# A change to a kernel

A Trainium2 kernel in Tile for eight cores. Each change is traced through the code before it is run; then its result is given, and at the end why.

## The inputs

From the reference program:

~~~python
D_MODEL = 1024
BATCH = 1
SEQ = 512
DEPTH = 2
CHUNK = 64
N_MEM = 256
D_MIX = D_MODEL
D_A = D_MIX // 2
D_B = D_MIX - D_A
HGRN_KDIM = 128
HGRN_HEADS = D_A // HGRN_KDIM
HGRN_VDIM = D_A // HGRN_HEADS
POOL_WINDOWS = (2, 4, 8, 16)
POOL_GROUPS = len(POOL_WINDOWS)
POOL_CH = D_B // POOL_GROUPS
D_IN = 4 * D_A + D_B
D_FF = ((8 * D_MODEL // 3) + 127) // 128 * 128
XA_HEADS = 4
XA_HEAD_DIM = D_MODEL // XA_HEADS
EPS = 1e-6
kernel_name = 'hymba_hgrn2_pool_macaron_memxattn'
_drawn_inputs = setup_float32
def setup_float32(seed: int = 0) -> dict:
    key = jax.random.key(0)
    ks = jax.random.split(key, 24)
    f32 = jnp.float32
    def nrm(k, shape, scale):
        return jax.random.normal(k, shape, f32) * scale
    def gain(k, shape):
        return 1.0 + 0.1 * jax.random.normal(k, shape, f32)
    L, D, F = DEPTH, D_MODEL, D_FF
    return {
        'x': nrm(ks[0], (BATCH, SEQ, D), 1.0),
        'mem': nrm(ks[1], (BATCH, N_MEM, D), 1.0),
        'ffn1_norm': gain(ks[2], (L, D)),
        'ffn1_w1': nrm(ks[3], (L, D, F), D ** -0.5),
        'ffn1_w3': nrm(ks[4], (L, D, F), D ** -0.5),
        'ffn1_w2': nrm(ks[5], (L, F, D), F ** -0.5),
        'mix_norm': gain(ks[6], (L, D)),
        'w_in': nrm(ks[7], (L, D, D_IN), D ** -0.5),
        'lb_logits': nrm(ks[8], (L, D_A), 1.0),
        'hgrn_norm': gain(ks[9], (L, D_A)),
        'pool_w': nrm(ks[10], (L, POOL_GROUPS, POOL_CH, POOL_CH), POOL_CH ** -0.5),
        'pool_scale': gain(ks[11], (L, D_B)),
        'w_out': nrm(ks[12], (L, D_MIX, D), D_MIX ** -0.5),
        'xa_norm': gain(ks[13], (L, D)),
        'mem_norm': gain(ks[14], (L, D)),
        'xa_wq': nrm(ks[15], (L, D, D), D ** -0.5),
        'xa_wkv': nrm(ks[16], (L, D, 2 * D), D ** -0.5),
        'xa_wo': nrm(ks[17], (L, D, D), D ** -0.5),
        'ffn2_norm': gain(ks[18], (L, D)),
        'ffn2_w1': nrm(ks[19], (L, D, F), D ** -0.5),
        'ffn2_w3': nrm(ks[20], (L, D, F), D ** -0.5),
        'ffn2_w2': nrm(ks[21], (L, F, D), F ** -0.5),
        'final_norm': gain(ks[22], (D,)),
    }
def setup_float32(seed=0):
    import zlib
    import numpy as np
    out = dict(_drawn_inputs(seed))
    spreads = {}
    factors = {'xa_norm': 4.622, 'mem_norm': 3.164}
    for name, (base, spread) in spreads.items():
        noise = np.random.default_rng([zlib.crc32(name.encode()), seed]).standard_normal(out[name].shape)
        drawn = base * np.exp(spread * noise) if base else spread * noise
        out[name] = __import__('jax').numpy.asarray(drawn.astype(out[name].dtype))
    for name, factor in factors.items():
        out[name] = (out[name] * factor).astype(out[name].dtype)
    return out
def setup_inputs():
    return {k: jnp.asarray(v).astype(jnp.bfloat16) for k, v in setup_float32(0).items()}
~~~

## The kernel

This version passes the check below.

~~~python
from contextlib import ExitStack
import numpy as np
import ml_dtypes
import concourse.bass as bass
from concourse import mybir
BF = mybir.dt.bfloat16
FH = mybir.dt.float16
I32 = mybir.dt.int32
F32 = mybir.dt.float32
ACTF = mybir.ActivationFunctionType
ALU = mybir.AluOpType
AX = mybir.AxisListType
GR = [list(range(8))]
CORES = ("core_a", "core_b", "hbm")
L = 2
EPS = 1e-6
TH = 256
TL = 32
FT = [(0, 128), (128, 128), (256, 96)]
def input_shard_spec():
    return {
        "ffn1_w1": (None, None, CORES),
        "ffn1_w3": (None, None, CORES),
        "ffn1_w2": (None, CORES, None),
        "ffn2_w1": (None, None, CORES),
        "ffn2_w3": (None, None, CORES),
        "ffn2_w2": (None, CORES, None),
    }
def _consts():
    s = np.arange(128)[:, None] % 32
    t = np.arange(32)[None, :]
    masks = np.zeros((128, 6, 32), np.float32)
    masks[:, 0] = s == t
    for j in range(5):
        masks[:, j + 1] = ((s >> (j + 1)) == (t >> (j + 1))) & (((s >> j) & 1) == 0) & (((t >> j) & 1) == 1)
    s = np.arange(128)[:, None]
    t = np.arange(128)[None, :]
    pool = np.zeros((4, 128, 3, 128), np.float32)
    for g, w in enumerate((2, 4, 8, 16)):
        d = t - s
        inside = (d >= 0) & (d < w)
        pool[g, :, 0] = inside / np.minimum(t + 1, w) - (s == t)
        pool[g, :, 1] = inside / w - (s == t)
        d = t + 128 - s
        pool[g, :, 2] = ((d >= 0) & (d < w)) / w
    cst = np.zeros((128, 5, 128), np.float32)
    cst[:, 0] = np.eye(128)
    cst[:, 1] = 1.0 / 1024
    cst[:, 2] = 1.0 / 128
    b = ml_dtypes.bfloat16
    rest = EPS
    for i in range(3):
        cst[i, 3] = np.float32(b(rest))
        rest -= float(b(rest))
        cst[i, 4] = 1.0
    return masks.astype(b), pool.astype(b), cst.astype(b)
class Emitter:
    def __init__(self):
        self.t = 0.0
        self.threads = []
        self.dma_t = 0.0
        self.pieces = []
        self.gate = None
        self.cur = None
        self.done = {}
    def add(self, gen, prio, at=0.0):
        self.threads.append([at, 1, prio, gen])
    def feed(self, lead):
        first = True
        while self.pieces and self.dma_t < self.t + lead and self.free(self.pieces[0]):
            self.one(first)
            first = False
    def free(self, p):
        return all(self.done.get(k, 0) >= n for k, n in p[3])
    def finish(self, key):
        self.done[key] = self.done.get(key, 0) + 1
    def one(self, gated):
        assert self.free(self.pieces[0]), self.pieces[0][2:]
        fn, dur, _, _ = self.pieces.pop(0)
        fn(self.gate if gated else None)
        self.dma_t = max(self.dma_t, self.t) + dur
    def need(self, label):
        last = max([i for i, p in enumerate(self.pieces) if p[2] == label], default=-1)
        for _ in range(last + 1):
            self.one(False)
    def run(self, lead):
        while self.threads:
            nxt = min(self.threads, key=lambda x: (x[0], x[1], x[2]))
            light = [x for x in self.threads if x[1] == 2 and x[0] <= self.t + 0.05]
            ready = [x for x in self.threads if x[1] != 2 and x[0] <= self.t + 0.05]
            if light:
                th = min(light, key=lambda x: (x[0], x[2]))
            elif ready:
                th = min(ready, key=lambda x: (x[1], x is not self.cur, x[2], x[0]))
            else:
                th = nxt
            if th[1] != 2:
                if th[0] > self.t + 0.8:
                    self.idle(th[0] - self.t - 0.5)
                self.t = max(self.t, th[0])
            self.feed(lead)
            alone = th[1] == 2
            if not alone:
                self.cur = th
            try:
                pe, lat, cls = next(th[3])
            except StopIteration:
                self.threads.remove(th)
                continue
            if alone:
                th[0] += lat
                if pe:
                    self.t = max(self.t, th[0] - lat) + pe
                    th[0] = self.t + lat
            else:
                self.t += pe
                th[0] = self.t + lat
            th[1] = cls
def kernel(tc, ins, outs):
    nc = tc.nc
    out = outs[0]
    ET = mybir.EngineType
    masks_np, pool_np, cst_np = _consts()
    masks_d = nc.inline_tensor(masks_np, name="hgrn_masks")
    pool_d = nc.inline_tensor(pool_np, name="pool_bands")
    cst_d = nc.inline_tensor(cst_np, name="cst_mats")
    with ExitStack() as es:
        P1 = es.enter_context(tc.sbuf_pool(name="p1", bufs=1))
        WF = es.enter_context(tc.sbuf_pool(name="wf", bufs=2))
        WM = es.enter_context(tc.sbuf_pool(name="wm", bufs=1))
        WO = es.enter_context(tc.sbuf_pool(name="wo", bufs=2))
        WK = es.enter_context(tc.sbuf_pool(name="wk", bufs=1))
        HGs = [es.enter_context(tc.sbuf_pool(name="hg%d" % h, bufs=1)) for h in range(2)]
        SCs = [es.enter_context(tc.sbuf_pool(name="sc%d" % h, bufs=3)) for h in range(2)]
        LVs = [es.enter_context(tc.sbuf_pool(name="lv%d" % h, bufs=3)) for h in range(2)]
        SP_ = es.enter_context(tc.sbuf_pool(name="sp", bufs=3))
        PS = es.enter_context(tc.psum_pool(name="ps", bufs=7))
        PW = es.enter_context(tc.psum_pool(name="pw", bufs=1))
        def big(h):
            return PS.tile([128, 512], F32, name="big", tag="ps")
        def sm(h, shape=(128, 256), dt=F32):
            return PS.tile(list(shape), dt, name="sm", tag="ps")
        E = Emitter()
        def mm(*a, **k):
            E.gate = nc.tensor.matmul(*a, **k)
            return E.gate
        warm = PW.tile([128, 512], F32, name="warm")
        wsrc = P1.tile([128, 256], BF, name="wsrc")
        nc.vector.memset(wsrc[:], 1.0)
        def keep_warm(idle):
            for _ in range(int(idle / 0.16)):
                nc.tensor.matmul(warm[:, 0:256], lhsT=wsrc[:, 0:128], rhs=wsrc[:], start=True, stop=True)
        E.idle = keep_warm
        pid = nc.sync.partition_id()
        head = pid // 2
        par = pid % 2
        hbuf = [[P1.tile([128, 8, 4, TL], FH, name="hb%d%d" % (h, i)) for i in range(2)] for h in range(2)]
        rbuf = [[P1.tile([128, 8, 128], FH, name="rb%d%d" % (h, i)) for i in range(2)] for h in range(2)]
        mbuf = [P1.tile([128, 8, 128], FH, name="mb%d" % h) for h in range(2)]
        SM = [P1.tile([128, 8, 256], FH, name="scm%d" % i) for i in range(4)]
        OM = [P1.tile([128, 8, 256], FH, name="oum%d" % i) for i in range(4)]
        X = [P1.tile([128, 8, TL], F32, name="x%d" % h) for h in range(2)]
        memn = P1.tile([128, 2, 1024], FH, name="memn")
        memT = P1.tile([128, 8, 256], FH, name="memT")
        fins = [memn[:].rearrange("p m (r d) -> p (m r) d", r=4), memT[:]]
        shared = fins + [t[:] for t in hbuf[0] + hbuf[1] + rbuf[0] + rbuf[1] + mbuf + SM + OM]
        cc = es.enter_context(tc.collective(replica_groups=GR, shared_outs=shared, sems=56))
        sems = list(cc.sems)
        es.enter_context(tc.manual_schedule(engines={ET.PE, ET.DVE, ET.Activation, ET.Pool, ET.SP}))
        def gather_many(dsts, srcs, gap):
            rv = sems.pop(0)
            n = 0
            for d, sr in zip(dsts, srcs):
                n += cc.remote_dma_broadcast_einops(d, sr, remote_sem=rv, repeat="R p f -> S p R f")
                E.dma_t = max(E.dma_t, E.t) + 1.456
                yield 0.0, gap, 0
            cc.wait_inc(rv, n, acquire=list(dsts))
        def exchange(dst, src, mode, dur=1.456):
            rv = sems.pop(0)
            if mode == "ag":
                i = cc.remote_dma_broadcast_einops(dst, src, remote_sem=rv, repeat="R p f -> S p R f")
            else:
                i = cc.remote_dma_broadcast_einops(dst, src, remote_sem=rv, rearrange="R p S f -> S p R f")
            cc.wait_inc(rv, i, acquire=[dst])
            E.dma_t = max(E.dma_t, E.t) + dur
        cst = P1.tile([128, 5, 128], BF, name="cst")
        gin = P1.tile([128, 128], BF, name="gin")
        gin2 = P1.tile([128, 128], BF, name="gin2")
        G = P1.tile([128, 128], F32, name="G")
        G2 = P1.tile([128, 128], F32, name="G2")
        F67 = [P1.tile([128, 2, 128], FH, name="f67%d" % h) for h in range(2)]
        for h in range(2):
            nc.gpsimd.memset(F67[h][:], 0.0)
        masks = P1.tile([128, 6, 32], BF, name="masks")
        bands = P1.tile([128, 3, 128], BF, name="bands")
        pw = P1.tile([128, L, 128], BF, name="pw")
        xin = WF.tile([64, 1024], BF, name="xin", tag="w2")
        mem_t = WF.tile([128, 2, 1024], BF, name="mem_t", tag="w1")
        msq = WF.tile([128, 1024], FH, name="msq", tag="w3")
        nc.vector.memset(gin[:], 0.0)
        nc.vector.memset(gin2[:], 0.0)
        for h in range(2):
            nc.sync.dma_start(out=xin[h * 32:(h + 1) * 32, :], in_=ins["x"][0, bass.ds(pid * 32 + h * 256, 32), :])
        nc.scalar.dma_start(out=cst[:], in_=cst_d[:, :, :])
        gcol = {}
        nc.scalar.dma_start(out=gin[0:16, :], in_=ins["ffn1_norm"][:, :].rearrange("l (k p) -> (l k) p", p=128))
        for l in range(L):
            gcol["ffn1_norm", l] = (G, l * 8)
        nc.sync.dma_start(out=mem_t[:], in_=ins["mem"][0].rearrange("(m p) d -> p m d", p=128))
        identb = cst[:, 0, :]
        ones_d = cst[:, 1, :]
        eps_l, eps_r = cst[0:3, 3, :], cst[0:3, 4, 0:TL]
        idh = P1.tile([128, 128], FH, name="idh")
        nc.vector.tensor_copy(idh[:], identb)
        ident = idh[:]
        def small_loads():
            r = 0
            for nm in ("mix_norm", "xa_norm", "mem_norm", "ffn2_norm"):
                nc.scalar.dma_start(out=gin2[r:r + 16, :], in_=ins[nm][:, :].rearrange("l (k p) -> (l k) p", p=128))
                for l in range(L):
                    gcol[nm, l] = (G2, r + l * 8)
                r += 16
            nc.scalar.dma_start(out=gin2[r:r + 8, :], in_=ins["final_norm"][:].rearrange("(k p) -> k p", p=128))
            gcol["final_norm", 0] = (G2, r)
            r += 8
            for nm in ("lb_logits", "hgrn_norm", "pool_scale"):
                nc.sync.dma_start(out=gin2[r:r + 2, :], in_=ins[nm][:, bass.ds(head * 128, 128)])
                for l in range(L):
                    gcol[nm, l] = (G2, r + l)
                r += 2
        def small_loads2():
            nc.sync.dma_start(out=masks[:], in_=masks_d[:, :, :])
            nc.sync.dma_start(out=bands[:], in_=pool_d[bass.ds(head, 1), :, :, :].rearrange("a p b c -> (a p) b c"))
            for l in range(L):
                nc.sync.dma_start(out=pw[:, l, :], in_=ins["pool_w"][l, bass.ds(head, 1), :, :].rearrange("a p b -> (a p) b"))
        def gain(nm, l):
            t, c = gcol[nm, l]
            return t[:, c:c + 8]
        def gscal(nm, l, k=0, n=1):
            t, c = gcol[nm, l]
            return t[:, c + k:c + k + n]
        W = {}
        def piece(label, dur, emit, after=()):
            def fn(gate):
                d = emit()
                if gate is not None:
                    tc.add_manual_dep(d.ins, gate.ins.name, mybir.DependencyInfo(mybir.DependencyClass.Sync, mybir.DependencyReason.DATA), reason="weight pacing")
            E.pieces.append((fn, dur, label, after))
        def get(label, make):
            if label not in W:
                W[label] = make()
            return W[label]
        def plan_ffn(pre, l):
            key = (pre, l)
            after = [((pre, 0), 2)] if l else []
            def make():
                return {"w1": WF.tile([128, 8, 352], BF, name="w1"), "w3": WF.tile([128, 8, 352], BF, name="w3"),
                        "w2": WF.tile([128, 3, 1024], BF, name="w2")}
            for n in ("w1", "w3"):
                for j in range(3):
                    k0, k1 = ((0, 3), (3, 6), (6, 8))[j]
                    def emit(n=n, k0=k0, k1=k1):
                        t = get(key, make)[n]
                        return nc.sync.dma_start(out=t[:, k0:k1, :], in_=ins[pre + "_" + n][l][k0 * 128:k1 * 128, :].rearrange("(k p) n -> p k n", p=128))
                    piece(key, 0.273 * (k1 - k0), emit, after)
            for j in range(3):
                def emit(j=j):
                    t = get(key, make)["w2"]
                    fm = FT[j][1]
                    return nc.sync.dma_start(out=t[0:fm, j, :], in_=ins[pre + "_w2"][l][j * 128:j * 128 + fm, :])
                piece((key, "w2"), 0.75, emit, after)
        def plan_wout(l):
            key = ("w_out", l)
            def emit(j):
                t = get(key, lambda: WO.tile([128, 2, 512], BF, name="w_out"))
                src = ins["w_out"][l].rearrange("(j r) n -> j r n", j=2)
                return nc.sync.dma_start(out=t[:, j, :], in_=src[j, bass.ds(head * 128, 128), bass.ds(par * 512, 512)])
            for j in range(2):
                piece(key, 0.4, lambda j=j: emit(j))
        def plan_kv(l):
            key = ("kv", l)
            after = [("mem", 1)] if l else []
            def emit(j, kh):
                t = get(key, lambda: WM.tile([128, 8, 2, 256], BF, name="wkv"))
                src = ins["xa_wkv"][l].rearrange("(k p) (j n) -> p k j n", p=128, j=2)
                return nc.sync.dma_start(out=t[:, kh * 4:kh * 4 + 4, j, :], in_=src[:, kh * 4:kh * 4 + 4, j, bass.ds(head * 256, 256)])
            def emit_q():
                t = get(("wqs", l), lambda: WM.tile([128, 4, 256], BF, name="wqs"))
                return nc.sync.dma_start(out=t[:], in_=ins["xa_wq"][l, bass.ds(par * 512, 512), bass.ds(head * 256, 256)].rearrange("(k p) n -> p k n", p=128))
            def emit_o():
                t = get(("wos", l), lambda: WM.tile([128, 2, 512], BF, name="wos"))
                return nc.sync.dma_start(out=t[:], in_=ins["xa_wo"][l, bass.ds(head * 256, 256), bass.ds(par * 512, 512)].rearrange("(k p) n -> p k n", p=128))
            for j in range(2):
                for kh in range(2):
                    piece(key, 0.76, lambda j=j, kh=kh: emit(j, kh), after)
            piece(("wqs", l), 0.8, emit_q, after)
            piece(("wos", l), 0.8, emit_o, after)
        def plan_win(l):
            for j in (1, 0, 2, 4, 3):
                for kh in range(2):
                    def emit(j=j, kh=kh):
                        t = get(("in", l), lambda: WK.tile([128, 8, 5, 128], BF, name="win"))
                        src = ins["w_in"][l].rearrange("(k p) (j n) -> p k j n", p=128, j=5)
                        return nc.sync.dma_start(out=t[:, kh * 4:kh * 4 + 4, j, :], in_=src[:, kh * 4:kh * 4 + 4, j, bass.ds(head * 128, 128)])
                    piece(("in", l), 0.73, emit, [(("in", 0), 2)] if l else [])
        def rsqrt(h, m, n, pe=0.0):
            y = HGs[h].tile([128, n], F32, name="rsy%d" % n)
            t = HGs[h].tile([128, n], F32, name="rst%d" % n)
            nc.vector.tensor_scalar(y[:].bitcast(I32), m.bitcast(I32), -0.5, float(0x5F3759DF), ALU.mult, ALU.add)
            yield pe, 0.23, 2
            nc.vector.tensor_tensor(t[:], y[:], y[:], ALU.mult)
            yield 0.0, 0.23, 2
            nc.vector.tensor_tensor(t[:], t[:], m, ALU.mult)
            yield 0.0, 0.23, 2
            nc.vector.scalar_tensor_tensor(t[:], t[:], -10.0 / 3, t[:], ALU.add, ALU.mult)
            yield 0.0, 0.23, 2
            nc.vector.scalar_tensor_tensor(y[:], t[:], 5.0, y[:], ALU.add, ALU.mult)
            yield 0.0, 0.23, 2
            return y
        def norm(h, g, res, parts=1):
            HG = HGs[h]
            sq = HG.tile([128, 8, TL], BF, name="sq")
            nc.scalar.activation(sq[:], X[h][:], ACTF.Square)
            xg = SCs[h].tile([128, 8, TL], F32, name="xg", tag="s")
            nc.vector.tensor_tensor(xg[:], X[h][:], g.unsqueeze(2).to_broadcast([128, 8, TL]), ALU.mult)
            yield 0.0, 0.5, 0
            ps = sm(h, (128, TL))
            mm(ps[:], lhsT=eps_l, rhs=eps_r, start=True, stop=False)
            for k in range(8):
                mm(ps[:], lhsT=ones_d, rhs=sq[:, k, :], start=False, stop=(k == 7))
            y = yield from rsqrt(h, ps[:], TL, 0.23)
            hn = HG.tile([128, 8, TL], FH, name="hn", tag="hn")
            for i in range(parts):
                k0, k1 = i * 8 // parts, (i + 1) * 8 // parts
                nc.vector.scalar_tensor_tensor(hn[:, k0:k1, :], xg[:, k0:k1, :], 0.375, y[:].unsqueeze(1).to_broadcast([128, k1 - k0, TL]), ALU.mult, ALU.mult)
            res.append(hn)
            if first_norm:
                first_norm.pop()
                if not first_norm:
                    keep_warm(4.0)
        first_norm = [0, 0]
        def gather(h, g):
            res = []
            yield from norm(h, g, res, 2)
            hn = res[0]
            for i in range(2):
                exchange(hbuf[h][i][:].rearrange("p r k t -> p r (k t)"), hn[:, i * 4:i * 4 + 4, :].rearrange("p k t -> p (k t)"), "ag", 0.73)
        def ffn(h, l, pre):
            HG, SC = HGs[h], SCs[h]
            yield from gather(h, gain(pre + "_norm", l))
            yield 0.0, 2.9, 1
            key = (pre, l)
            E.need(key)
            w = W[key]
            ha = hbuf[h]
            hid = HG.tile([128, 3, TH], FH, name="hid")
            def up(ps, wn, fi):
                f0, fm = FT[fi]
                for k in range(8):
                    mm(ps[0:fm, :], lhsT=w[wn][:, k, f0:f0 + fm], rhs=ha[k // 4][:, :, k % 4, :], start=(k == 0), stop=(k == 7))
            def tanh(ps, n, fm):
                th = SC.tile([128, n], F32, name="th", tag="s")
                nc.scalar.activation(th[0:fm, :], ps[0:fm, 0:n], ACTF.Tanh, scale=0.5)
                return th
            def gate(th, pa, pb, n, fm, dst):
                u = SC.tile([128, n], F32, name="u", tag="s")
                nc.vector.scalar_tensor_tensor(u[0:fm, :], th[0:fm, :], 1.0, pa[0:fm, 0:n], ALU.add, ALU.mult)
                nc.vector.tensor_tensor(dst, u[0:fm, :], pb[0:fm, 0:n], ALU.mult)
            pa, pb = big(h), big(h)
            for fi in range(2):
                up(pa[:, fi * 256:fi * 256 + 256], "w1", fi)
                yield 1.05, 0.0, 1
            th = tanh(pa, 512, 128)
            for fi in range(2):
                up(pb[:, fi * 256:fi * 256 + 256], "w3", fi)
                yield 1.05, 0.0, 1
            gate(th, pa, pb, 512, 128, hid[:, 0:2, :].rearrange("p f t -> p (f t)"))
            pa, pb = sm(h), sm(h)
            up(pa[:], "w1", 2)
            th = tanh(pa, 256, 96)
            yield 1.05, 0.0, 1
            up(pb[:], "w3", 2)
            gate(th, pa, pb, 256, 96, hid[0:96, 2, :])
            yield 1.05, 0.0, 1
            E.need((key, "w2"))
            snd = [HG.tile([128, 8, 4, TL], FH, name="snd%d" % i, tag="snd%d" % i) for i in range(2)]
            rb = rbuf[h]
            for mq in range(2):
                pss = [big(h) for _ in range(2)]
                for fi0, fi1 in ((0, 2), (2, 3)):
                    for pi in range(2):
                        for mi in range(2):
                            m = mq * 4 + pi * 2 + mi
                            for fi in range(fi0, fi1):
                                fm = FT[fi][1]
                                mm(pss[pi][:, mi * 256:(mi + 1) * 256], lhsT=w["w2"][0:fm, fi, m * 128:(m + 1) * 128], rhs=hid[0:fm, fi, :],
                                   start=(fi == 0 and mi == 0), stop=(fi == 2), skip_group_check=True)
                    if fi0 == 0:
                        yield 1.05, 0.0, 1
                for pi in range(2):
                    src = pss[pi][:].rearrange("p (m s t) -> p m s t", m=2, s=8)
                    dst = snd[mq][:, :, pi * 2:pi * 2 + 2, :].rearrange("p s m t -> p m s t")
                    if pi == 0:
                        nc.scalar.activation(dst, src, ACTF.Copy, scale=0.25)
                    else:
                        nc.vector.tensor_scalar(dst, src, 0.25, None, ALU.mult)
                exchange(rb[mq][:], snd[mq][:].rearrange("p s m t -> p s (m t)"), "a2a", 0.73)
                if mq == 0:
                    yield 0.53, 0.0, 1
            E.finish(key)
            yield 0.53, 2.6, 0
            for i in range(2):
                ps = sm(h, (128, 128))
                for s in range(8):
                    last = mm(ps[:], lhsT=ident, rhs=rb[i][:, s, :], start=(s == 0), stop=(s == 7))
                xv = X[h][:, i * 4:i * 4 + 4, :].rearrange("p k t -> p (k t)")
                nc.vector.tensor_tensor(xv, xv, ps[:], ALU.add)
            if pre == "ffn2" and l == 0:
                summed.append(last)
            yield 1.05, 0.45, 2
        summed = []
        st = {}
        def mixer(h, l):
            HG, SC, LV = HGs[h], SCs[h], LVs[h]
            yield from gather(h, gain("mix_norm", l))
            yield 0.0, 2.9, 1
            E.need(("in", l))
            win = W["in", l]
            ha = hbuf[h]
            def proj(ps, j):
                for k in range(8):
                    mm(ps, lhsT=win[:, k, j, :], rhs=ha[k // 4][:, :, k % 4, :], start=(k == 0), stop=(k == 7))
            fp, qp = sm(h), sm(h)
            proj(fp[:], 1)
            tz = SC.tile([128, TH], F32, name="tz", tag="s")
            nc.scalar.activation(tz[:], fp[:], ACTF.Tanh, scale=0.5)
            yield 1.05, 0.0, 1
            proj(qp[:], 0)
            f = HG.tile([128, TH], F32, name="f")
            nc.vector.tensor_scalar(f[:], tz[:], homlb[:, l:l + 1], flb[:, l:l + 1], ALU.mult, ALU.add)
            qk = LV.tile([128, 2, TH], FH, name="qk0", tag="qk")
            nc.vector.tensor_scalar(qk[:, 1, :], tz[:], -0.5, 0.5, ALU.mult, ALU.add)
            q0 = HG.tile([128, TH], FH, name="q0")
            nc.scalar.activation(q0[:], qp[:], ACTF.Copy, scale=omlb[:, l:l + 1])
            nc.vector.tensor_tensor(qk[:, 0, :], q0[:], f[:], ALU.mult)
            yield 1.05, 0.0, 1
            iu = big(h)
            proj(iu[:, 0:256], 2)
            yield 1.05, 0.0, 1
            proj(iu[:, 256:512], 4)
            iuT = HG.tile([128, 2, TH], FH, name="iuT")
            nc.scalar.activation(iuT[:].rearrange("p j t -> p (j t)"), iu[:], ACTF.Copy)
            tots = {0: f}
            qks = {0: qk}
            def total(lv):
                nb = TH >> lv
                tv = tots[lv - 1][:].rearrange("p (b two) -> p b two", two=2)
                tn = HG.tile([128, nb], F32, name="tot%d" % lv)
                nc.vector.tensor_tensor(tn[:], tv[:, :, 0], tv[:, :, 1], ALU.mult)
                tots[lv] = tn
            def level_update(lv):
                s = 1 << (lv - 1)
                nb = TH // (2 * s)
                old, new = qks[lv - 1], LV.tile([128, 2, TH], FH, name="qk%d" % lv, tag="qk")
                moved = [[512, 128], [256 - s, 2], [2 * s, nb], [1, s]]
                kept = [[512, 128], [256 + s, 2], [2 * s, nb], [1, s]]
                tot = tots[lv - 1]
                nc.vector.tensor_tensor(bass.AP(new[:].tensor, s, moved), bass.AP(old[:].tensor, s, moved),
                                        bass.AP(tot[:].tensor, 0, [[2 * nb, 128], [1, 2], [2, nb], [0, s]]), ALU.mult)
                nc.scalar.activation(bass.AP(new[:].tensor, 0, kept), bass.AP(old[:].tensor, 0, kept), ACTF.Copy)
                total(lv)
                qks[lv] = new
            level_update(1)
            yield 1.05, 0.0, 1
            gp = sm(h)
            proj(gp[:], 3)
            E.finish(("in", l))
            tg = SC.tile([128, TH], F32, name="tg", tag="s")
            nc.scalar.activation(tg[:], gp[:], ACTF.Tanh, scale=0.5)
            ivp = sm(h, (128, 2, 2, 128), FH)
            for c in range(2):
                for j in range(2):
                    nc.tensor.transpose(ivp[:, c, j, :], iuT[:, j, c * 128:(c + 1) * 128], ident)
            iuv = HG.tile([128, 2, 2, 128], FH, name="iuv")
            nc.vector.tensor_copy(iuv[:], ivp[:])
            sg = HG.tile([128, TH], F32, name="sg")
            nc.vector.scalar_tensor_tensor(sg[:], tg[:], 1.0, gp[:], ALU.add, ALU.mult)
            nc.gpsimd.tensor_scalar(sg[:], sg[:], ngh[:, l:l + 1], None, ALU.mult)
            yield 1.3, 0.5, 0
            am = HG.tile([128, 6, 2, 32], FH, name="am")
            G = sm(h, (128, 6, 2, 32))
            far = sm(h, (128, 320))
            def low(lv):
                kk = qks[max(lv - 1, 0)][:, 1, :]
                qq = q0[:] if lv == 0 else qks[lv - 1][:, 0, :]
                for c in range(2):
                    for b in range(4):
                        t0 = c * 128 + b * 32
                        mm(G[b * 32:b * 32 + 32, lv, c, :], lhsT=kk[:, t0:t0 + 32], rhs=qq[:, t0:t0 + 32], start=True, stop=True, tile_position=(0, b * 32))
            oT = HG.tile([128, TH], FH, name="oT")
            yT = HG.tile([128, TH], FH, name="yT")
            while h == 1 and ("u", l) not in st:
                yield 0.0, 0.3, 0
            pp = sm(h)
            for c in range(2):
                first = h == 0 and c == 0
                mm(pp[:, c * 128:(c + 1) * 128], lhsT=iuv[:, c, 1, :], rhs=bands[:, 0 if first else 1, :], start=True, stop=first)
                if not first:
                    prev = iuv[:, 0, 1, :] if c == 1 else st["u", l]
                    mm(pp[:, c * 128:(c + 1) * 128], lhsT=prev, rhs=bands[:, 2, :], start=False, stop=True)
            if h == 0:
                st["u", l] = iuv[:, 1, 1, :]
            pT = HG.tile([128, TH], FH, name="pT")
            nc.scalar.activation(pT[:], pp[:], ACTF.Copy)
            low(0)
            level_update(2)
            low(1)
            level_update(3)
            yield 0.55, 0.7, 0
            py = sm(h)
            mm(py[:], lhsT=pw[:, l, :], rhs=pT[:], start=True, stop=True)
            nc.scalar.activation(yT[:], py[:], ACTF.Copy, scale=gscal("pool_scale", l))
            low(2)
            level_update(4)
            low(3)
            level_update(5)
            yield 0.5, 0.85, 0
            low(4)
            level_update(6)
            low(5)
            nc.vector.tensor_tensor(am[:], G[:], masks[:].unsqueeze(2).to_broadcast([128, 6, 2, 32]), ALU.mult)
            k5, q5 = qks[5][:, 1, :], qks[5][:, 0, :]
            for c in range(2):
                for b in (0, 2):
                    t0 = c * 128 + b * 32
                    mm(far[b * 32:b * 32 + 32, 256 + c * 32:288 + c * 32], lhsT=k5[:, t0:t0 + 32], rhs=q5[:, t0 + 32:t0 + 64],
                       start=True, stop=True, tile_position=(0, b * 32))
            level_update(7)
            yield 0.4, 0.95, 0
            k6, q6 = qks[6][:, 1, :], qks[6][:, 0, :]
            for c in range(2):
                mm(far[0:64, 128 + c * 64:192 + c * 64], lhsT=k6[:, c * 128:c * 128 + 64], rhs=q6[:, c * 128 + 64:c * 128 + 128],
                   start=True, stop=True, tile_position=(0, 0))
            level_update(8)
            k7, q7 = qks[7][:, 1, :], qks[7][:, 0, :]
            q8, k8 = qks[8][:, 0, :], qks[8][:, 1, :]
            yield 0.1, 0.65, 0
            mm(far[:, 0:128], lhsT=k7[:, 0:128], rhs=q7[:, 128:256], start=True, stop=True)
            f8 = HG.tile([128, 128], FH, name="f8")
            fz = F67[h]
            nc.scalar.activation(f8[:], far[:, 0:128], ACTF.Copy)
            nc.vector.tensor_copy(fz[0:64, :, 64:128], far[0:64, 128:256].rearrange("p (c t) -> p c t", c=2))
            for b in (0, 2):
                nc.vector.tensor_copy(fz[b * 32:b * 32 + 32, :, b * 32 + 32:b * 32 + 64], far[b * 32:b * 32 + 32, 256:320].rearrange("p (c t) -> p c t", c=2))
            yield 0.1, 0.65, 0
            while h == 1 and ("S", l) not in st:
                yield 0.0, 0.3, 0
            op = sm(h)
            for c in range(2):
                cs = slice(c * 128, c * 128 + 128)
                if h == 1:
                    mm(op[:, cs], lhsT=q8[:, cs], rhs=st["S", l][:], start=(c == 0), stop=False, skip_group_check=True)
                for lv in range(6):
                    for b in range(4):
                        p = slice(b * 32, b * 32 + 32)
                        mm(op[p, cs], lhsT=am[p, lv, c, :], rhs=iuv[p, c, 0, :], start=(lv == 0 and c == 0 and h == 0),
                           stop=False, tile_position=(b * 32, b * 32), skip_group_check=True)
                mm(op[:, cs], lhsT=fz[:, c, :], rhs=iuv[:, c, 0, :], start=False, stop=(c == 0), skip_group_check=True)
                if c == 1:
                    mm(op[:, cs], lhsT=f8[:], rhs=iuv[:, 0, 0, :], start=False, stop=True, skip_group_check=True)
            osq = HG.tile([128, TH], FH, name="osq")
            oss = HG.tile([128, 4], F32, name="oss")
            for c in range(2):
                nc.scalar.activation(osq[:, c * 128:(c + 1) * 128], op[:, c * 128:(c + 1) * 128], ACTF.Square, accum_out=oss[:, c:c + 1])
            yield 1.1, 0.65, 2
            nc.vector.tensor_scalar(oss[:, 2:4], oss[:, 0:2], 1.0 / 128, EPS, ALU.mult, ALU.add)
            yield 0.0, 0.23, 2
            orr = yield from rsqrt(h, oss[:, 2:4], 2)
            on = HG.tile([128, TH], FH, name="on")
            for c in range(2):
                nc.vector.tensor_scalar(on[:, c * 128:(c + 1) * 128], op[:, c * 128:(c + 1) * 128], orr[:, c:c + 1], 0.375, ALU.mult, ALU.mult)
            yield 0.0, 0.5, 0
            otp = sm(h, (128, TH), FH)
            for c in range(2):
                nc.tensor.transpose(otp[:, c * 128:(c + 1) * 128], on[:, c * 128:(c + 1) * 128], ident)
            nc.vector.tensor_tensor(oT[:], otp[:], sg[:], ALU.mult)
            yield 0.13, 0.6, 0
            E.need(("w_out", l))
            wo = W["w_out", l]
            snd = HG.tile([128, 8, 4, TL], FH, name="sndm", tag="snd0")
            for pi in range(2):
                ps = big(h)
                for mi in range(2):
                    m = pi * 2 + mi
                    for j, src in ((1, yT), (0, oT)):
                        mm(ps[:, mi * 256:(mi + 1) * 256], lhsT=wo[:, j, m * 128:(m + 1) * 128], rhs=src[:], start=(j == 1), stop=(j == 0))
                src = ps[:].rearrange("p (m s t) -> p m s t", m=2, s=8)
                dst = snd[:, :, pi * 2:pi * 2 + 2, :].rearrange("p s m t -> p m s t")
                if pi == 0:
                    nc.scalar.activation(dst, src, ACTF.Copy)
                else:
                    nc.vector.tensor_copy(dst, src)
            E.finish(("w_out", l))
            mb = mbuf[h]
            exchange(mb[:], snd[:].rearrange("p s m t -> p s (m t)"), "a2a", 0.73)
            if h == 0:
                yield 1.05, 0.0, 1
                kt_ps = sm(h, (128, 2, 128), FH)
                for c in range(2):
                    nc.tensor.transpose(kt_ps[:, c, :], k8[:, c * 128:(c + 1) * 128], ident)
                kt = HG.tile([128, 2, 128], FH, name="kt")
                nc.scalar.activation(kt[:], kt_ps[:], ACTF.Copy)
                yield 0.13, 0.6, 1
                sp = sm(h, (128, 128))
                for c in range(2):
                    mm(sp[:], lhsT=kt[:, c, :], rhs=iuv[:, c, 0, :], start=(c == 0), stop=(c == 1))
                S = SP_.tile([128, 128], FH, name="S")
                nc.scalar.activation(S[:], sp[:], ACTF.Copy)
                st["S", l] = S
                yield 0.13, 1.2, 0
            else:
                yield 1.05, 2.6, 0
            ps = sm(h)
            mv = mb[:].rearrange("p (g r) f -> p g (r f)", r=2)
            for g in range(4):
                mm(ps[:], lhsT=ident, rhs=mv[:, g, :], start=(g == 0), stop=(g == 3))
            xv = X[h][:].rearrange("p k t -> p (k t)")
            nc.vector.tensor_tensor(xv, xv, ps[:], ALU.add)
            yield 0.53, 0.45, 2
        def xattn(h, l):
            HG, SC = HGs[h], SCs[h]
            while len(sent) <= l:
                yield 0.0, 1.0, 0
            res = []
            yield from norm(h, gain("xa_norm", l), res)
            hn = res[0]
            yield 0.0, 0.5, 0
            sp = sm(h)
            for k in range(8):
                for hh in range(4):
                    mm(sp[hh * 32:(hh + 1) * 32, :], lhsT=hn[:, k, :], rhs=SM[k % 4][:, 2 * hh + k // 4, :],
                       start=(k == 0), stop=(k == 7), tile_position=(0, hh * 32), skip_group_check=True)
            nmx = HG.tile([128, 1], F32, name="nmx")
            nc.vector.tensor_reduce(nmx[:], sp[:], axis=AX.X, op=ALU.max, negate=True)
            yield 1.1, 0.55, 2
            p = SC.tile([128, 256], F32, name="pe", tag="s")
            sums = HG.tile([128, 1], F32, name="sums")
            nc.scalar.activation(p[:], sp[:], ACTF.Exp, bias=nmx[:], accum_out=sums[:])
            yield 0.0, 0.5, 2
            rsm = HG.tile([128, 1], F32, name="rsm")
            nc.vector.reciprocal(rsm[:], sums[:])
            yield 0.0, 0.2, 2
            pb = HG.tile([128, 256], FH, name="pbf")
            nc.vector.tensor_scalar(pb[:], p[:], rsm[:], None, ALU.mult)
            yield 0.0, 0.45, 0
            tp = sm(h, (128, 2, 128), FH)
            for mt in range(2):
                nc.tensor.transpose(tp[:, mt, :], pb[:, mt * 128:(mt + 1) * 128], ident)
            pt = HG.tile([128, 2, 128], FH, name="ptT")
            nc.vector.tensor_copy(pt[:], tp[:])
            yield 0.13, 0.5, 0
            op = sm(h, (128, 8, TL))
            for m in range(8):
                for i in range(8):
                    hh, mt = i // 2, i % 2
                    c = (m % 4) * 128
                    mm(op[:, m, :], lhsT=OM[mt * 2 + c // 256][:, 2 * hh + m // 4, c % 256:c % 256 + 128],
                       rhs=pt[:, mt, hh * 32:(hh + 1) * 32], start=(i == 0), stop=(i == 7))
                if m == 3:
                    yield 0.8, 0.0, 0
            nc.vector.tensor_tensor(X[h][:], X[h][:], op[:], ALU.add)
            yield 0.8, 0.45, 2
        mss = P1.tile([128, 4], F32, name="mss")
        def memory():
            yield 0.0, 0.0, 2
            for m in range(2):
                nc.scalar.activation(msq[:, 0:1024], mem_t[:, m, :], ACTF.Square, scale=1.0 / 16, accum_out=mss[:, m:m + 1])
            nc.vector.tensor_scalar(mss[:, 2:4], mss[:, 0:2], 0.25, EPS, ALU.mult, ALU.add)
            mr = yield from rsqrt(1, mss[:, 2:4], 2)
            for m in range(2):
                nc.vector.tensor_scalar(memn[:, m, :], mem_t[:, m, :], mr[:, m:m + 1], 0.375, ALU.mult, ALU.mult)
            yield 0.0, 1.5, 1
            yield from memory_layer(0)
            yield 0.0, 2.0, 1
            yield from memory_layer(1)
        sent = []
        def memory_layer(l):
            E.need(("kv", l))
            wkv = W["kv", l]
            for k in range(8):
                tp = sm(1, (128, 256), FH)
                for m in range(2):
                    nc.tensor.transpose(tp[:, m * 128:(m + 1) * 128], memn[:, m, k * 128:(k + 1) * 128], ident)
                g = gscal("mem_norm", l, k)
                if k % 2:
                    nc.scalar.activation(memT[:, k, :], tp[:], ACTF.Copy, scale=g)
                else:
                    nc.vector.tensor_scalar(memT[:, k, :], tp[:], g, None, ALU.mult)
                if k % 4 == 3:
                    yield 0.6, 0.3, 1
            kvT = []
            for j in range(2):
                ps = big(1)
                for d in range(2):
                    for k in range(8):
                        mm(ps[:, d * 256:(d + 1) * 256], lhsT=wkv[:, k, j, d * 128:(d + 1) * 128], rhs=memT[:, k, :], start=(k == 0), stop=(k == 7))
                t = P1.tile([128, 2, 256], FH, name="kvT%d" % j)
                nc.scalar.activation(t[:].rearrange("p d m -> p (d m)"), ps[:], ACTF.Copy, scale=(1.0 / 16, 1.0)[j])
                kvT.append(t)
                yield 2.1, 0.0, 1
            if l == 0:
                E.finish("mem")
            E.need(("wqs", l))
            wqs = W["wqs", l]
            wqT = P1.tile([128, 2, 4, 128], BF, name="wqT")
            tp = sm(1, (128, 2, 4, 128), BF)
            for d in range(2):
                for k in range(4):
                    nc.tensor.transpose(tp[:, d, k, :], wqs[:, k, d * 128:(d + 1) * 128], identb)
            nc.vector.tensor_copy(wqT[:], tp[:])
            yield 0.53, 1.2, 1
            E.need(("wos", l))
            wos = W["wos", l]
            snds = P1.tile([128, 2, 4, 256], FH, name="snds")
            for i in range(2):
                ps = big(1)
                for ki in range(2):
                    for d in range(2):
                        mm(ps[:, ki * 256:(ki + 1) * 256], lhsT=wqT[:, d, i * 2 + ki, :], rhs=kvT[0][:, d, :], start=(d == 0), stop=(d == 1))
                nc.scalar.activation(snds[:, 0, i * 2:i * 2 + 2, :].rearrange("p k m -> p (k m)"), ps[:], ACTF.Copy)
            yield 1.05, 0.0, 1
            for i in range(2):
                ps = big(1)
                for d in range(2):
                    mm(ps[:], lhsT=kvT[1][:, d, i * 128:(i + 1) * 128], rhs=wos[:, d, :], start=(d == 0), stop=(d == 1))
                nc.vector.tensor_copy(snds[:, 1, i * 2:i * 2 + 2, :].rearrange("p k m -> p (k m)"), ps[:])
            yield 1.05, 0.5, 1
            if l == 1:
                while len(summed) < 2:
                    yield 0.0, 1.0, 1
                for i in range(2):
                    c = nc.gpsimd.tensor_copy(snds[:, i, :, 0:1], snds[:, i, :, 0:1])
                    for x in summed:
                        tc.add_manual_dep(c.ins, x.ins.name, mybir.DependencyInfo(mybir.DependencyClass.Sync, mybir.DependencyReason.DATA), reason="layer-0 readers done")
            yield from gather_many([t[:] for t in SM], [snds[:, 0, i, :] for i in range(4)], (1.5, 2.0)[l])
            yield from gather_many([t[:] for t in OM], [snds[:, 1, i, :] for i in range(4)], (1.5, 2.0)[l])
            sent.append(l)
            yield 0.0, 0.0, 1
        def final(h):
            HG = HGs[h]
            res = []
            yield from norm(h, gain("final_norm", 0), res)
            hn = res[0]
            yield 0.0, 0.5, 0
            tp = sm(h, (128, 256), FH)
            for k in range(8):
                j = k // 2
                nc.tensor.transpose(tp[32 * j:32 * j + 32, (k % 2) * 128:(k % 2) * 128 + 128], hn[:, k, :], ident, tile_position=(0, 32 * j))
            fo = HG.tile([128, 256], BF, name="fo", tag="snd0")
            nc.vector.tensor_copy(fo[:], tp[:])
            fin = fins[h]
            exchange(fin, fo[:].bitcast(FH), "ag")
            hb = fin.bitcast(BF)
            for j in range(4):
                nc.sync.dma_start(out=out[0, h * 256:(h + 1) * 256, j * 256:(j + 1) * 256].rearrange("(r t) d -> t r d", t=TL), in_=hb[32 * j:32 * j + 32, :, :])
            yield 0.5, 0.0, 0
        plan_ffn("ffn1", 0)
        plan_kv(0)
        for l in range(L):
            if l == 1:
                plan_ffn("ffn1", 1)
            plan_win(l)
            plan_wout(l)
            plan_ffn("ffn2", l)
            if l == 0:
                plan_kv(1)
        small_loads()
        E.need(("ffn1", 0))
        xps = sm(0, (128, 8, 64), BF)
        for k in range(8):
            nc.tensor.transpose(xps[:, k, :], xin[:, k * 128:(k + 1) * 128], identb[0:64, 0:64])
        for h in range(2):
            nc.vector.tensor_copy(X[h][:], xps[:, :, h * 32:(h + 1) * 32])
        gps = sm(0, (128, 128), BF)
        nc.tensor.transpose(gps[:], gin[:], identb)
        nc.vector.tensor_copy(G[:], gps[:])
        lb = P1.tile([128, 2], F32, name="lb")
        omlb = P1.tile([128, 2], F32, name="omlb")
        homlb = P1.tile([128, 2], F32, name="homlb")
        flb = P1.tile([128, 2], F32, name="flb")
        ngh = P1.tile([128, 2], F32, name="ngh")
        lt = P1.tile([128, 8], F32, name="lt")
        small_loads2()
        def setup2():
            yield 0.0, 8.0, 1
            gps = sm(1, (128, 128), BF)
            nc.tensor.transpose(gps[:], gin2[:], identb)
            nc.vector.tensor_copy(G2[:], gps[:])
            l0, l1 = gscal("lb_logits", 0), gscal("lb_logits", 1)
            nc.vector.tensor_tensor(lt[:, 0:1], l0, l1, ALU.max)
            nc.vector.tensor_scalar(lt[:, 1:3], gscal("lb_logits", 0, 0, 2), lt[:, 0:1], None, ALU.subtract)
            nc.scalar.activation(lt[:, 3:5], lt[:, 1:3], ACTF.Exp)
            nc.vector.tensor_tensor(lt[:, 5:6], lt[:, 3:4], lt[:, 4:5], ALU.add)
            nc.vector.reciprocal(lt[:, 6:7], lt[:, 5:6])
            nc.vector.memset(lb[:, 0:1], 0.0)
            nc.vector.tensor_tensor(lb[:, 1:2], lt[:, 4:5], lt[:, 6:7], ALU.mult)
            nc.vector.tensor_scalar(omlb[:], lb[:], -1.0, 1.0, ALU.mult, ALU.add)
            nc.vector.tensor_scalar(homlb[:], omlb[:], 0.5, None, ALU.mult)
            nc.vector.tensor_tensor(flb[:], lb[:], homlb[:], ALU.add)
            nc.vector.tensor_scalar(ngh[:], gscal("hgrn_norm", 0, 0, 2), 0.5, None, ALU.mult)
            yield 0.1, 0.5, 1
            yield from memory()
        def half(h):
            for l in range(L):
                yield from ffn(h, l, "ffn1")
                yield from mixer(h, l)
                yield from xattn(h, l)
                yield from ffn(h, l, "ffn2")
            yield from final(h)
        E.t = 0.0
        E.add(half(0), 0)
        E.add(half(1), 1)
        E.add(setup2(), 0.5)
        E.run(1.0)
~~~

## The check

Each version is built for the chip and then run in the instruction-level simulator with its race detector on. The run must end, and the outputs must be finite and agree with the reference within bounds. A version can fail by a data race, a semaphore race, a deadlock, NaN or inf, wrong values, a read of memory that it has not written, or a refusal by the build. The simulator fills memory that was never written with NaN and refuses most reads of bytes that still belong to an earlier tile. Tile gives a tile its slot at its first write; tiles of one tag take their slots in the order in which the code first writes them, while other ready work may be reordered; a deadlock over slots is found when the kernel is built. The race detector takes semaphore waits and drains, with what follows from them, as order. Queue order serves between TensorE's matmuls and transposes, except in the row-tile case below; on another engine it does not order a compute instruction's write after an earlier compute instruction's read, whatever the distance. It also counts as data races, when nothing orders them, two engines on one PSUM bank and 32-partition quadrant, reads included; two matmuls from different row tiles of one tiling mode into one bank and quadrant; and two Pool instructions in which different Q7 cores both read or both write the same 16 partitions, the cores being counted from each operand's start partition. A wait on an engine's compute instruction covers its earlier compute instructions. Most reads of SBUF or PSUM bytes last written under another tensor's name are refused, padding included.

## Change 1, to the kernel above

~~~diff
--- before.py
+++ after.py
@@ -63,8 +63,8 @@
         self.gate = None
         self.cur = None
         self.done = {}
-    def add(self, gen, prio, at=0.0):
-        self.threads.append([at, 1, prio, gen])
+    def add(self, gen, prio, cls=1):
+        self.threads.append([0.0, cls, prio, gen])
     def feed(self, lead):
         first = True
         while self.pieces and self.dma_t < self.t + lead and self.free(self.pieces[0]):
@@ -194,11 +194,15 @@
         masks = P1.tile([128, 6, 32], BF, name="masks")
         bands = P1.tile([128, 3, 128], BF, name="bands")
         pw = P1.tile([128, L, 128], BF, name="pw")
-        xin = WF.tile([64, 1024], BF, name="xin", tag="w2")
+        early = WF.tile([128, 3072], BF, name="early", tag="w2")
+        xrow = early[:, 0:2048].rearrange("p (m d) -> p m d", m=2)
+        xin = early[0:64, 2048:3072]
         mem_t = WF.tile([128, 2, 1024], BF, name="mem_t", tag="w1")
         msq = WF.tile([128, 1024], FH, name="msq", tag="w3")
         nc.vector.memset(gin[:], 0.0)
         nc.vector.memset(gin2[:], 0.0)
+        for m in range(2):
+            nc.sync.dma_start(out=xrow[:, m, :], in_=ins["x"][0, m * 128:(m + 1) * 128, :])
         for h in range(2):
             nc.sync.dma_start(out=xin[h * 32:(h + 1) * 32, :], in_=ins["x"][0, bass.ds(pid * 32 + h * 256, 32), :])
         nc.scalar.dma_start(out=cst[:], in_=cst_d[:, :, :])
@@ -206,7 +210,6 @@
         nc.scalar.dma_start(out=gin[0:16, :], in_=ins["ffn1_norm"][:, :].rearrange("l (k p) -> (l k) p", p=128))
         for l in range(L):
             gcol["ffn1_norm", l] = (G, l * 8)
-        nc.sync.dma_start(out=mem_t[:], in_=ins["mem"][0].rearrange("(m p) d -> p m d", p=128))
         identb = cst[:, 0, :]
         ones_d = cst[:, 1, :]
         eps_l, eps_r = cst[0:3, 3, :], cst[0:3, 4, 0:TL]
@@ -239,6 +242,7 @@
         def gscal(nm, l, k=0, n=1):
             t, c = gcol[nm, l]
             return t[:, c + k:c + k + n]
+        queue = [nc.scalar]
         W = {}
         def piece(label, dur, emit, after=()):
             def fn(gate):
@@ -261,7 +265,7 @@
                     k0, k1 = ((0, 3), (3, 6), (6, 8))[j]
                     def emit(n=n, k0=k0, k1=k1):
                         t = get(key, make)[n]
-                        return nc.sync.dma_start(out=t[:, k0:k1, :], in_=ins[pre + "_" + n][l][k0 * 128:k1 * 128, :].rearrange("(k p) n -> p k n", p=128))
+                        return queue[0].dma_start(out=t[:, k0:k1, :], in_=ins[pre + "_" + n][l][k0 * 128:k1 * 128, :].rearrange("(k p) n -> p k n", p=128))
                     piece(key, 0.273 * (k1 - k0), emit, after)
             for j in range(3):
                 def emit(j=j):
@@ -334,11 +338,6 @@
                 k0, k1 = i * 8 // parts, (i + 1) * 8 // parts
                 nc.vector.scalar_tensor_tensor(hn[:, k0:k1, :], xg[:, k0:k1, :], 0.375, y[:].unsqueeze(1).to_broadcast([128, k1 - k0, TL]), ALU.mult, ALU.mult)
             res.append(hn)
-            if first_norm:
-                first_norm.pop()
-                if not first_norm:
-                    keep_warm(4.0)
-        first_norm = [0, 0]
         def gather(h, g):
             res = []
             yield from norm(h, g, res, 2)
@@ -347,8 +346,9 @@
                 exchange(hbuf[h][i][:].rearrange("p r k t -> p r (k t)"), hn[:, i * 4:i * 4 + 4, :].rearrange("p k t -> p (k t)"), "ag", 0.73)
         def ffn(h, l, pre):
             HG, SC = HGs[h], SCs[h]
-            yield from gather(h, gain(pre + "_norm", l))
-            yield 0.0, 2.9, 1
+            if (h, l, pre) != (0, 0, "ffn1"):
+                yield from gather(h, gain(pre + "_norm", l))
+                yield 0.0, 2.9, 1
             key = (pre, l)
             E.need(key)
             w = W[key]
@@ -774,16 +774,47 @@
             plan_ffn("ffn2", l)
             if l == 0:
                 plan_kv(1)
+        E.need(("ffn1", 0))
+        queue[0] = nc.sync
+        nc.sync.dma_start(out=mem_t[:], in_=ins["mem"][0].rearrange("(m p) d -> p m d", p=128))
+        E.need((("ffn1", 0), "w2"))
         small_loads()
-        E.need(("ffn1", 0))
+        keep_warm(3.5)
+        gps = sm(0, (128, 128), BF)
+        nc.tensor.transpose(gps[:], gin[:], identb)
+        nc.vector.tensor_copy(G[:], gps[:])
+        xss = P1.tile([128, 4], F32, name="xss")
+        xsn = memT[:].rearrange("p (m k) t -> p m (k t)", m=2)
+        for m in range(2):
+            nc.scalar.activation(msq[:], xrow[:, m, :], ACTF.Square, accum_out=xss[:, m:m + 1])
+        nc.vector.tensor_scalar(xss[:, 2:4], xss[:, 0:2], 1.0 / 1024, EPS, ALU.mult, ALU.add)
+        chain = rsqrt(0, xss[:, 2:4], 2)
+        while True:
+            try:
+                next(chain)
+            except StopIteration as e:
+                xr = e.value
+                break
+        for m in range(2):
+            nc.vector.tensor_scalar(xsn[:, m, :], xrow[:, m, :], xr[:, m:m + 1], 0.375, ALU.mult, ALU.mult)
+        for i in range(2):
+            tp = sm(0, (128, 4, 256), FH)
+            for k in range(4):
+                for m in range(2):
+                    nc.tensor.transpose(tp[:, k, m * 128:(m + 1) * 128], xsn[:, m, (i * 4 + k) * 128:(i * 4 + k + 1) * 128], ident)
+            for k in range(4):
+                dst = hbuf[0][i][:, :, k, :]
+                src = tp[:, k, :].rearrange("p (r t) -> p r t", r=8)
+                g = gscal("ffn1_norm", 0, i * 4 + k)
+                if k % 2:
+                    nc.scalar.activation(dst, src, ACTF.Copy, scale=g)
+                else:
+                    nc.vector.tensor_scalar(dst, src, g, None, ALU.mult)
         xps = sm(0, (128, 8, 64), BF)
         for k in range(8):
             nc.tensor.transpose(xps[:, k, :], xin[:, k * 128:(k + 1) * 128], identb[0:64, 0:64])
         for h in range(2):
             nc.vector.tensor_copy(X[h][:], xps[:, :, h * 32:(h + 1) * 32])
-        gps = sm(0, (128, 128), BF)
-        nc.tensor.transpose(gps[:], gin[:], identb)
-        nc.vector.tensor_copy(G[:], gps[:])
         lb = P1.tile([128, 2], F32, name="lb")
         omlb = P1.tile([128, 2], F32, name="omlb")
         homlb = P1.tile([128, 2], F32, name="homlb")
@@ -792,7 +823,7 @@
         lt = P1.tile([128, 8], F32, name="lt")
         small_loads2()
         def setup2():
-            yield 0.0, 8.0, 1
+            yield 0.0, 6.0, 0
             gps = sm(1, (128, 128), BF)
             nc.tensor.transpose(gps[:], gin2[:], identb)
             nc.vector.tensor_copy(G2[:], gps[:])
@@ -819,6 +850,6 @@
             yield from final(h)
         E.t = 0.0
         E.add(half(0), 0)
-        E.add(half(1), 1)
-        E.add(setup2(), 0.5)
+        E.add(half(1), 1, 2)
+        E.add(setup2(), 0.5, 2)
         E.run(1.0)
~~~

### Trace

1. Hunks in order.
   - `Emitter.add`: start time is always 0.0 and the class is an argument.
   - `xin` becomes a slice of `early` [128, 3072] BF, tag `w2`, with `xrow` in columns 0:2048. Two SP DMAs load x rows 0..255.
   - The `mem_t` DMA (tag `w1`) moves after the first weights.
   - `queue[0]` sends `w1`/`w3` DMAs to ACT first, then SP.
   - The `first_norm` warm-up is removed.
   - `ffn` skips the gather for (0, 0, "ffn1"), which drops two semaphores and two remote writes to `hbuf[0]`.
   - The preamble forces all ffn1 weights, warms PE, builds `G`, normalises 256 tokens through `msq`, `xss`, `xsn` (in `memT`), and fills `hbuf[0][0..1]` through two PSUM `tp` tiles.
   - `setup2` waits 6.0 with class 0; `half(1)` and `setup2` start in class 2.

2. `early`: 3072 × 2 = 6144 bytes, equal to `w2` at 3 × 1024 × 2. Columns 0:2048 of all 128 partitions are written by the two `xrow` DMAs; `early[0:64, 2048:3072]` by the two `xin` DMAs. Partitions 64..127 of the last columns are never written; are they read? `xin[:, k*128:...]` covers 64 partitions only, with `identb[0:64, 0:64]`. No unwritten read.

3. Slots of `WF` (two per tag). Tag `w1`: ffn1 `w1` is first written in `E.need(("ffn1", 0))`, then `mem_t`. Tag `w3`: ffn1 `w3`, then `msq` at the first Square. Tag `w2`: `early`, then ffn1 `w2`. None of the six has to wait. The forced pieces carry no gate, because `need` calls `self.one(False)`, and `queue` is defined before any emit runs.

4. Can the third tenant, ffn2 layer 0, lock up? Its pieces have `after = []`. Slots come from a pool of free ones: `early` is last read by `xps` in the preamble, and `mem_t` and `msq` are finished once `memory()` makes `memn`. By hand: `setup2` resumes at about t = 6.5, and the `memn` writes are emitted near t = 11. After the preamble `dma_t` is 16 × 0.273 + 3 × 0.75 = 6.6. Then come kv 4.64, w_in 7.3 and w_out 0.8, plus exchanges, so ffn2 pieces start at t of about 21 or later. A free slot exists by then. ffn1 layer 1 still waits for `(("ffn1", 0), 2)`. No cycle.

5. Scheduler start. Three threads at 0.0; the light ones are `setup2` (prio 0.5) and half 1. `setup2` goes to time 6.0, class 0. Half 1 runs `norm` as far as `yield 0.0, 0.5, 0`. Half 0 then enters `ffn`; `E.need(key)` finds no piece (last = -1) and `W[key]` exists. Half 1 sends its gather at about t = 3.4 and is ready near 5.3. `setup2` fills `G2`, `homlb` and `flb` at about 6.5. Half 0's mixer norm, the first user of `G2` outside `setup2`, comes near 14. Every gain is written before its read.

6. PSUM tag `ps`, 7 slots. The preamble uses `gps`, two `tp` and `xps`, each read at once. At a yield `ffn` holds at most two or so, the mixer at most `G` and `far`, memory none across its steps. One step then adds two or three. The sum stays at 7 or below, so slot deadlock closes.

7. Semaphores. Before: per half and layer 4 + 3 + 4 = 11, times 4 = 44, plus 2 for `final` and 4 for memory = 50 of 56. Six were spare; now 48 are used. Both the two sends and the two `wait_inc` calls go together on every core, so no wait lacks its increments.

8. Layout of `hbuf[0]`. Core r holds tokens r*32 + h*256, so half 0 is tokens 0..255, exactly `xrow`. For i = 0, k = 0, columns 0:128 of `xsn[:, m, :]` are transposed to `tp[:, 0, m*128:...]`; token r*32 + t splits through `"p (r t) -> p r t"`. The last trip, i = 1, k = 3, takes columns 896:1024 with gain column 7. The reader uses `ha[k // 4][:, :, k % 4, :]`. Indices agree.

9. Values. `xss` holds the sum of squares; × 1/1024 + EPS gives the mean. `rsqrt` returns y·(t² − 10t/3 + 5), and 0.375 completes the step as in `norm`. The manual `next` loop takes `e.value`, which is `y`. Gain is applied per channel by `g` [128, 1] from `G`, written earlier. fp16 holds squares of unit normals (about 25). Values close.

10. `xsn` is a view of `memT`: [128, 8, 256] as [128, 2, 1024]. It is written by DVE and read by PE; `memory_layer(0)` later overwrites it under the same tensor, a tracked write after read. Could a remote write reach `memT` early? Only `final(1)` targets it, far behind all memory gathers.

11. `tp` bank: 4 × 256 × 2 = 2048 bytes, one bank. ACT reads odd k and DVE even k of this same bank, with no data dependency between them. The Trainium skill's PSUM page counts read against read as a collision. The dependency tracker, however, serialises any same-bank pair of two engines within one tensor, so DVE k = 0, ACT k = 1 and so on are ordered by waits. Closed. Reads are fp16 from PSUM into SBUF and the transposes write fp16 to an fp16 tile, both legal.

12. Cross-core race on `hbuf[0]`: core A now writes it locally, and core B's mixer gather later overwrites it remotely. A's ACT/DVE writes precede A's `up` matmuls by semaphore. These feed `hid`, then `snd`, then the a2a to B. B's `X` add needs `rbuf` from all eight senders, and only then does `norm` produce `hn` and B broadcast. Both `hbuf[0]` parts are read in every `up`, including fi = 2, before any `snd` is complete. Ordered.

13. Removed gather: did it order anything else? The first remote writes are now half 1's gather into `hbuf[1]` and half 0's a2a into `rbuf[0]`; neither buffer has an earlier access on any core. Nothing is lost.

14. Remaining new accesses. `msq` is rewritten on ACT under the same tile. `rsy2`/`rst2` of half 0 are released once `xsn` is written, before the mixer takes them again. `keep_warm(3.5)` emits 21 matmuls into `warm` from `wsrc`, which is memset beforehand. The ACT DMAs for weights need no slot wait. `xss` adds only a few bytes.

15. Weighing: no certain fault is left. The riskiest new access is the local fill of `hbuf[0]` against the peers' mixer broadcast, closed by `exchange(rb[mq][:], ...)`, whose wait needs every core's finished reads. Second is the ACT/DVE sharing of the `tp` bank, closed by same-tensor bank tracking. Residual doubt lies in emission timing over slots. The forecast is a pass.

Verdict before the run: it passes the check (chance of passing: 84 in 100).

### Result

The version passed the check.

## Why change 1 passed

A near version read memory that it had not written, or went out of bounds:

~~~text
concourse.bass_interp.WorkerFailure: Worker process crashed during simulation: 2 (exit code 1), 3 (exit code 1), 4 (exit code 1), 5 (exit code 1), 6 (exit code 1), 7 (exit code 1), 8 (exit code 1)
Worker 2 raised RuntimeError: Attempt to read data for sbuf tensor G2_172 (id: 33) accessed memory that's uninitialized
(The other workers' errors are in this exception's `raised`, and on stderr.)
~~~

From that version to this one:

~~~diff
--- before.py
+++ after.py
@@ -64,6 +64,6 @@
         self.cur = None
         self.done = {}
-    def add(self, gen, prio, at=0.0):
-        self.threads.append([at, 1, prio, gen])
+    def add(self, gen, prio, cls=1):
+        self.threads.append([0.0, cls, prio, gen])
     def feed(self, lead):
         first = True
@@ -243,4 +243,5 @@
             t, c = gcol[nm, l]
             return t[:, c + k:c + k + n]
+        queue = [nc.scalar]
         W = {}
         def piece(label, dur, emit, after=()):
@@ -265,5 +266,5 @@
                     def emit(n=n, k0=k0, k1=k1):
                         t = get(key, make)[n]
-                        return nc.sync.dma_start(out=t[:, k0:k1, :], in_=ins[pre + "_" + n][l][k0 * 128:k1 * 128, :].rearrange("(k p) n -> p k n", p=128))
+                        return queue[0].dma_start(out=t[:, k0:k1, :], in_=ins[pre + "_" + n][l][k0 * 128:k1 * 128, :].rearrange("(k p) n -> p k n", p=128))
                     piece(key, 0.273 * (k1 - k0), emit, after)
             for j in range(3):
@@ -775,5 +776,7 @@
                 plan_kv(1)
         E.need(("ffn1", 0))
+        queue[0] = nc.sync
         nc.sync.dma_start(out=mem_t[:], in_=ins["mem"][0].rearrange("(m p) d -> p m d", p=128))
+        E.need((("ffn1", 0), "w2"))
         small_loads()
         keep_warm(3.5)
@@ -821,5 +824,5 @@
         small_loads2()
         def setup2():
-            yield 0.0, 8.0, 1
+            yield 0.0, 6.0, 0
             gps = sm(1, (128, 128), BF)
             nc.tensor.transpose(gps[:], gin2[:], identb)
@@ -848,5 +851,5 @@
         E.t = 0.0
         E.add(half(0), 0)
-        E.add(half(1), 1)
-        E.add(setup2(), 0.5)
+        E.add(half(1), 1, 2)
+        E.add(setup2(), 0.5, 2)
         E.run(1.0)
~~~

The fragile place is when `G2` gets written. `small_loads()` fills only `gin2`; the write is `nc.vector.tensor_copy(G2[:], gps[:])` inside `setup2`, a coroutine whose place in the program is set by the `Emitter` model clock. A tile must be written in the code before it is read, so `setup2` has to resume before half 0's mixer reads `gain("mix_norm", l)`. These rules come from the code and the message.

Without half 0's first gather, half 0 never leaves class 1 until the end of its first `ffn`. In the near version all threads start in class 1 and the running thread wins ties (`x is not self.cur`). Half 0 therefore runs six trips of 1.05, then 1.05, 0.53, 1.05 and 0.53, to t = 9.46, before `setup2` is first entered. Its `yield 0.0, 8.0, 1` sets it to 17.46, while half 0's mixer norm comes at about 13.6. The message, uninitialised `G2_172`, fits; the reading instruction is likely the mixer norm's `xg` multiply, which it does not name.

Here `E.add(setup2(), 0.5, 2)` enters `setup2` first, at t = 0, and `yield 0.0, 6.0, 0` lets it beat class-1 work at about 6.5, well before the mixer norm near 14.

The trace in hindsight. The forecast was right. Step 5 decided it: "`setup2` goes to time 6.0, class 0", with `G2` filled near 6.5 and first used outside `setup2` near 14; a recount gives 6.53 for the resume. Step 15 ranked `hbuf[0]` and the `tp` bank as the riskiest places, although the near run shows that the `G2` emission order was. Step 6's total of 7 slots or fewer was stated without a full count, so it rested on a guess; the pass settles it for this build, as it does the emission-timing doubt in step 15. The semaphore recount holds: 44 + 2 + 4 = 50, less 2 is 48. The bank sharing in step 11 is settled for the simulator only; a chip was not run.

To carry over. When a change removes a yield or wait from one coroutine of a model-clock emitter, recompute when every other coroutine is first entered and check that each shared tile is still written in the code before its first reader.
